# A change to a kernel

A Trainium2 kernel in Tile. Each change is traced through the code before it is run; then its result is given, and at the end why.

## The inputs

From the reference program:

~~~python
D_MODEL = 1024
BATCH = 1
SEQ = 512
DEPTH = 2
N_A = DEPTH // 2
N_B = DEPTH - N_A
CONV_WIDTH = 31
N_HEADS = 8
HEAD_DIM = 64
V_DIM = 2 * HEAD_DIM
QK_WIDTH = 2 * N_HEADS * HEAD_DIM
V_WIDTH = N_HEADS * V_DIM
N_BUCKETS = 32
MAX_DISTANCE = 128
Q_BLOCK = 128
N_EXPERTS = 16
N_GROUPS = 4
EXPERTS_PER_GROUP = N_EXPERTS // N_GROUPS
TOP_K = 2
D_EXPERT = 512
ALPHA = (2.0 * DEPTH) ** 0.25
BETA = (8.0 * DEPTH) ** -0.25
LN_EPS = 1e-5
kernel_name = "yoco_conformer_diffattn_grouped_moe"
_drawn_inputs = setup_inputs
def setup_inputs(seed: int = 0) -> dict:
    key = jax.random.key(seed)
    ks = jax.random.split(key, 32)
    nrm = jax.random.normal
    D, f32 = D_MODEL, jnp.float32
    w_kv_k = nrm(ks[9], (D, QK_WIDTH), f32) * D ** -0.5
    w_kv_v = nrm(ks[10], (D, V_WIDTH), f32) * D ** -0.5 * BETA
    return {
        "x": nrm(ks[0], (BATCH, SEQ, D), f32),
        "a_w_pw1": nrm(ks[1], (N_A, D, 2 * D), f32) * D ** -0.5,
        "a_b_pw1": 0.02 * nrm(ks[2], (N_A, 2 * D), f32),
        "a_w_dw": nrm(ks[3], (N_A, CONV_WIDTH, D), f32) * CONV_WIDTH ** -0.5,
        "a_b_dw": 0.02 * nrm(ks[4], (N_A, D), f32),
        "a_ln_g": 1.0 + 0.02 * nrm(ks[5], (N_A, D), f32),
        "a_ln_b": 0.02 * nrm(ks[6], (N_A, D), f32),
        "a_w_pw2": nrm(ks[7], (N_A, D, D), f32) * D ** -0.5 * BETA,
        "a_b_pw2": 0.02 * nrm(ks[8], (N_A, D), f32),
        "w_kv": jnp.concatenate([w_kv_k, w_kv_v], axis=1),
        "b_w_q": nrm(ks[11], (N_B, D, QK_WIDTH), f32) * D ** -0.5,
        "b_lambda": 0.1 * nrm(ks[12], (N_B, 4, HEAD_DIM), f32),
        "b_subln_g": 1.0 + 0.02 * nrm(ks[13], (N_B, V_DIM), f32),
        "b_w_o": nrm(ks[14], (N_B, V_WIDTH, D), f32) * V_WIDTH ** -0.5 * BETA,
        "rel_bias": 0.5 * nrm(ks[15], (N_BUCKETS, N_HEADS), f32),
        "ln_mix_g": 1.0 + 0.02 * nrm(ks[16], (DEPTH, D), f32),
        "ln_mix_b": 0.02 * nrm(ks[17], (DEPTH, D), f32),
        "ln_ffn_g": 1.0 + 0.02 * nrm(ks[18], (DEPTH, D), f32),
        "ln_ffn_b": 0.02 * nrm(ks[19], (DEPTH, D), f32),
        "router_w": nrm(ks[20], (D, N_EXPERTS), f32) * D ** -0.5,
        "router_bias": 0.01 * nrm(ks[21], (N_EXPERTS,), f32),
        "moe_w_gate": nrm(ks[22], (DEPTH, N_EXPERTS, D, D_EXPERT), f32) * D ** -0.5,
        "moe_w_up": nrm(ks[23], (DEPTH, N_EXPERTS, D, D_EXPERT), f32) * D ** -0.5,
        "moe_w_down": nrm(ks[24], (DEPTH, N_EXPERTS, D_EXPERT, D), f32) * D_EXPERT ** -0.5 * BETA,
    }
def setup_inputs(seed=0):
    import zlib
    import numpy as np
    out = dict(_drawn_inputs(seed))
    spreads = {}
    factors = {'a_b_pw1': 3.638, 'b_subln_g': 4.482}
    for name, (base, spread) in spreads.items():
        noise = np.random.default_rng([zlib.crc32(name.encode()), seed]).standard_normal(out[name].shape)
        drawn = base * np.exp(spread * noise) if base else spread * noise
        out[name] = __import__('jax').numpy.asarray(drawn.astype(out[name].dtype))
    for name, factor in factors.items():
        out[name] = (out[name] * factor).astype(out[name].dtype)
    return out
~~~

## The kernel

This version passes the check below. Parts that the changes do not touch are left out, as marked.

~~~python
import itertools
import math
from contextlib import ExitStack
import numpy as np
import concourse.bass as bass
import concourse.tile as tile
from concourse import mybir
from concourse._compat import with_exitstack
F32 = mybir.dt.float32
F32R = mybir.dt.float32r
F16 = mybir.dt.float16
I32 = mybir.dt.int32
AF = mybir.ActivationFunctionType
ALU = mybir.AluOpType
ET = mybir.EngineType
# ... lines 16 to 18 left out
P = 128
D = 1024
T = 512
NT = T // P
KC = D // P
TAPS = 31
HEADS = 8
E = 16
NG = 4
F = 512
# ... lines 29 to 32 left out
MAX_EXTRA = 7
FIRST = ((0, 0), (1, 0), (0, 1), (2, 0), (1, 1), (0, 2), (2, 1), (1, 2), (0, 3))
RAW = 4
# ... lines 36 to 49 left out
MID = 10
Y_BUFS = 1
# ... lines 52 to 55 left out
L_REL = 384
def shape_constants():
# ... lines 58 to 71 left out
    oh = np.zeros((33, L_REL), np.float32)
# ... lines 73 to 83 left out
    def add(self, eng, cost, fn, reads=(), writes=(), prio=0):
        i = len(self.todo)
        after = set()
        for k in reads:
            after.add(self.writer.get(k))
            self.readers.setdefault(k, set()).add(i)
        for k in writes:
            after.add(self.writer.get(k))
            after |= self.readers.pop(k, set())
            self.writer[k] = i
        after -= {None, i}
        self.todo.append((eng, cost, fn, after, (prio, i)))
# ... lines 96 to 103 left out
        free, ready = {}, [i for i in range(n) if not missing[i]]
# ... lines 105 to 123 left out
        self.tiles = tiles
# ... lines 125 to 131 left out
        self.get = get
# ... lines 133 to 136 left out
        self.buf, self.at = buf, 0
    def tile(self, shape):
        n = math.prod(shape[1:])
        v = self.buf[0:shape[0], self.at:self.at + n]
        self.at += n
        return v.rearrange("p (a b) -> p a b", b=shape[2]) if len(shape) == 3 else v
@with_exitstack
def trunk(ctx: ExitStack, tc, x, a_w_pw1, a_b_pw1, a_w_dw, a_b_dw, a_ln_g, a_ln_b, a_w_pw2, a_b_pw2,
# ... lines 145 to 148 left out
    V, A, G, S, PE = nc.vector, nc.scalar, nc.gpsimd, nc.sync, nc.tensor
    uid = [0]
    def nm(s):
        uid[0] += 1
        return f"{s}_{uid[0]}"
    cp = ctx.enter_context(tc.tile_pool(name="cp", bufs=1))
    ring = ctx.enter_context(tc.tile_pool(name="ring", bufs=1, reuse_waits="tile"))
    wide = ctx.enter_context(tc.tile_pool(name="wide", bufs=1, reuse_waits="tile"))
    pst = ExitStack()
    psum = {}
    def psum_plan(**tags):
        pst.close()
        p = pst.enter_context(tc.tile_pool(name=nm("ps"), bufs=1, space=PSUM, reuse_waits="tile"))
# ... lines 162 to 164 left out
    dr = ctx.enter_context(tc.tile_pool(name="dr", bufs=1, space=DRAM))
    def pbank(tag, shape):
        p, n = psum[tag]
        return p.tile(shape, F32, tag=tag, name=nm(tag), bufs=n)
    def bank(shape):
        return pbank("mm", shape)
# ... lines 171 to 173 left out
    nxt, under_way = {}, []
    home, far = (ring, "raw", RAW), (wide, "c", 4)
    ways = [[home]]
    def load(src, shape, queue=None):
        queue = queue or S
        way = ways[-1]
        way.append(way.pop(0))
        pool, tag, n = way[-1]
        raw = pool.tile(shape, F32, tag=tag, name=nm("raw"), bufs=n)
        to = [(raw[:, i], part) for i, part in enumerate(src)] if isinstance(src, (list, tuple)) else [(raw, src)]
        ins = [queue.dma_start(*t).ins for t in to]
        if len(under_way) >= IN_FLIGHT:
            for i in ins:
                tc.add_manual_dep(i, under_way[-IN_FLIGHT].name, mybir.DependencyInfo(
                    mybir.DependencyClass.Sync, mybir.DependencyReason.DATA), reason="loads under way")
        if queue is S:
            under_way.append(ins[-1])
        nxt["load"] = ins[-1]
        return raw
# ... lines 193 to 195 left out
    def two_parts(src):
        hi, lo = (ring.tile(list(src.shape), F32R, tag=t, name=nm(t), bufs=4) for t in ("hi", "lo"))
# ... lines 198 to 211 left out
    def dense_pieces(w, c0, get=piece):
# ... lines 213 to 215 left out
        PE.matmul(acc, sh, mh, start=first, stop=False)
        PE.matmul(acc, sh, ml, start=False, stop=False)
        return PE.matmul(acc, sl, mh, start=False, stop=last).ins
    xs = [dr.tile([T, D], F32, name=f"xs{i}") for i in range(2)]
    x1 = dr.tile([T, D], F32, name="x1")
    ys = [dr.tile([T, D], F32, name=f"ys{i}") for i in range(2)]
# ... lines 222 to 238 left out
    iota1 = cp.tile([P, P], F16, name="iota1")
    with tc.tile_pool(name="wide0", bufs=1, reuse_waits="tile", side="right") as ip:
# ... lines 241 to 245 left out
    V.tensor_scalar(tidp, tid, 1.0, None, op0=ALU.add)
    rb = cp.tile([P, E], F32, name="rb")
    def rstd_of(dst, var, n, scale=None, eps=EPS):
# ... lines 249 to 272 left out
    def transpose_tokens(dsts, src, strided, get=tbank):
# ... lines 274 to 294 left out
    def t4(name, shape, dt=F32):
        return cp.tile(shape, dt, tag=name, name=nm(name))
    def load_sigmoid(after):
        A.activation(cp.tile([P, 1], F32, tag="sgl", name=nm("sgl")), after, AF.Sigmoid)
    def route_tasks(plan, b, R, room):
# ... lines 300 to 330 left out
        last = len(done) == NT
# ... lines 332 to 348 left out
        V.tensor_scalar(pad, ips, 0.0, 4096.0, op0=ALU.is_equal, op1=ALU.mult)
        V.scalar_tensor_tensor(ix, ips, -1.0, pad, op0=ALU.add, op1=ALU.add)
    def select_tasks(plan, b, R, z, zk, banks, late):
# ... lines 352 to 368 left out
        if k == NT - 1:
            ips = R["pc"][:, NT, E:E + 1]
# ... lines 371 to 383 left out
        V.tensor_reduce(m1, g, axis=AX.X, op=ALU.add)
        V.reciprocal(m1, m1)
        V.tensor_scalar(m1, m1, 1.0 / ALPHA, None, op0=ALU.mult)
        V.tensor_tensor(g, g, m1.to_broadcast([P, NT, E]), op=ALU.mult)
# ... lines 388 to 398 left out
        V.tensor_scalar(nb, cnt, float(P), None, op0=ALU.is_gt)
# ... lines 400 to 403 left out
    def bring_forward(R, pool):
        def t(name, shape, dt=F32):
            return pool.tile(shape, dt, tag=name, name=nm(name), bufs=1)
        nb, n = R["nb"], E - MID
        over, sc, hot, h1, stay, pi = (t(k, [P, E]) for k in ("bfo", "bfs", "bfh", "bf1", "bfn", "bfp"))
        mx, has, at = t("bfx", [P, 1]), t("bfa", [P, 1]), slice(MID, MID + 1)
        V.tensor_scalar(sc, eidx, MID - .5, None, op0=ALU.is_gt)
        V.scalar_tensor_tensor(over, nb, 0.0, sc, op0=ALU.is_gt, op1=ALU.mult)
        V.tensor_scalar(sc, eidx, -1.0, float(E), op0=ALU.mult, op1=ALU.add)
        V.tensor_tensor(sc, sc, over, op=ALU.mult)
        V.tensor_reduce(mx, sc, axis=AX.X, op=ALU.max)
        V.scalar_tensor_tensor(hot, sc, mx[:, 0:1], over, op0=ALU.is_equal, op1=ALU.mult)
        V.tensor_scalar(has, mx, 0.0, None, op0=ALU.is_gt)
        V.tensor_copy(h1, hot)
        V.scalar_tensor_tensor(h1[:, at], hot[:, at], 1.0, has, op0=ALU.add, op1=ALU.subtract)
        V.tensor_scalar(stay, hot, -1.0, 1.0, op0=ALU.mult, op1=ALU.add)
        def change(a, k, tag):
            rest = list(a.shape[3:])
            full = [P, k, n] + rest
            m = lambda v: (v[:, None, MID:E, None] if rest else v[:, None, MID:E]).to_broadcast(full)
            old, new = t(tag + "o", [P, k, 1] + rest, a.dtype), t(tag + "n", [P, k, 1] + rest)
            prod = pool.tile([P, NT, P], F16, tag="oh", name=nm("prod"), bufs=3).rearrange("p a b -> p (a b)")
            prod = prod.bitcast(F32)[:, 0:math.prod(full[1:])]
            prod = prod.rearrange("p (b e k) -> p b e k", b=k, e=n) if rest else prod.rearrange("p (b e) -> p b e", b=k)
            G.tensor_copy(old, a[:, :, at])
            G.tensor_tensor(prod, a[:, :, MID:E], m(h1), op=ALU.mult)
            if rest:
                V.tensor_reduce(new[:, :, 0], prod.rearrange("p b e k -> p b k e"), axis=AX.X, op=ALU.add)
            else:
                V.tensor_reduce(new, prod, axis=AX.X, op=ALU.add)
            G.tensor_tensor(prod, old.to_broadcast(full), m(hot), op=ALU.mult)
            G.tensor_tensor(a[:, :, MID:E], a[:, :, MID:E], m(stay), op=ALU.mult)
            G.tensor_tensor(a[:, :, MID:E], a[:, :, MID:E], prod, op=ALU.add)
            G.tensor_copy(a[:, :, at], new)
        V.tensor_copy(pi, eidx)
        for a, k, tag in ((pi[:, None], 1, "bfi"), (nb[:, None], 1, "bfb"), (R["pos"], NT, "bfq"), (R["gp"], NT, "bfg")):
            change(a, k, tag)
# ... lines 441 to 447 stand in the diff
    def raw_pool(side=None):
        return tc.tile_pool(name=nm("raw"), bufs=1, reuse_waits="tile", **({"side": side} if side else {}))
    def moe(l, R, xsrc, ydst, more, order, pre, ahead):
        with ExitStack() as st:
            mp = st.enter_context(tc.tile_pool(name=f"moe{l}", bufs=2, reuse_waits="tile"))
            under_way.clear()
            ways.append([*order[2:4], order[-1], *order[4:], *order[:2]])
            st.callback(ways.pop)
            xg_bufs = {}
            def onehot(pcol):
                oh = mp.tile([P, NT, P], F16, tag="oh", name=nm("oh"), bufs=3)
# ... lines 459 to 471 stand in the diff
                V.tensor_tensor(sg[:, :n], t[:, :n], gps[:, :, 0], op=ALU.add)
                return sg
            def gather(ixcol, i):
                if i % 2 not in xg_bufs:
                    xg_bufs[i % 2] = mp.tile([P, D], F32, name=f"xg{i}_{l}", bufs=1)
                    G.memset(xg_bufs[i % 2], 0.0)
                xg = xg_bufs[i % 2]
                G.indirect_dma_start(out=xg, out_offset=None, in_=xsrc[:, :],
# ... lines 480 to 488 stand in the diff
                if isinstance(w, list):
                    return [r if isinstance(r, list) else parts(r) for r in w]
                v = w.rearrange("(p j) f -> p j f", j=KC)
                return [get(v[:, 4 * h:4 * h + 4], [P, 4, F]) for h in range(2)]
            def halves_out(w, get=piece):
                if isinstance(w, list):
                    return [parts(r.rearrange("p a b -> p (a b)").rearrange("p (j d) -> p j d", j=2)) for r in w]
                v = w.rearrange("(p j) d -> p j d", j=4)
                return [get(v[:, 2 * h:2 * h + 2], [P, 2, D]) for h in range(2)]
            def project(xh, xl, w, between=None):
                acc = bank([P, F])
                for h in range(2):
                    if h and between:
                        between()
                    for j in range(4):
                        k = 4 * h + j
                        wh, wl = w[h][j // 2]
                        mm3(acc, xh[:, k], xl[:, k], wh[:, j % 2], wl[:, j % 2], k == 0, k == KC - 1)
                return acc
            def gated(w, xT, between=None, sg=None):
                g = project(*xT, halves_in(w), between)
                if sg is None:
                    sg = mp.tile([P, F], F32, tag="sg", name=nm("sg"), bufs=1)
                A.activation(sg, g, AF.Silu)
                return sg
            def product(w, xT, sg):
                u = project(*xT, halves_in(w))
                V.tensor_tensor(sg, sg, u, op=ALU.mult)
                return sg
            def turned(hh):
                hT = mp.tile([P, 4, P], F32R, tag="hTh", name=nm("hTh"), bufs=1)
                hL = mp.tile([P, 4, P], F32R, tag="hTl", name=nm("hTl"), bufs=1)
                hv = hh.rearrange("t (p j) -> t j p", j=4)
                pt = tbank([P, 4, P])
                for j in range(4):
                    PE.transpose(pt[:, j], hv[:, j], ident)
                split(hT, hL, pt)
                return hT, hL
            def new_y():
                return mp.tile([P, D], F32, tag="y", name=nm("y"), bufs=Y_BUFS)
# ... lines 529 to 534 stand in the diff
                        wh, wl = wdp[h][j]
                        k = 2 * h + j
# ... lines 537 to 548 stand in the diff
                for k, e in enumerate(es):
                    if e not in ohs:
                        ohs[e] = onehot(R["pos"][:, :, e:e + 1])
                    for b in range(NT):
                        PE.matmul(ips[:, k:k + 1], ohs[e][:, b], tidp[:, b:b + 1], start=(b == 0), stop=(b == NT - 1))
                t = slot_rows(ips, len(es))
                for k, e in enumerate(es):
                    rows[e] = t[:, k:k + 1]
            def find(es, ohs):
                fps = tbank([P, len(es), 4])
                for k, e in enumerate(es):
                    for b in range(NT):
                        PE.matmul(fps[:, k], ohs[e][:, b], R["gp"][:, b, MID if e == "mid" else e], start=(b == 0),
# ... lines 562 to 567 stand in the diff
            def extra_block(j):
                def t(name, shape, dt=F32):
                    return mp.tile(shape, dt, tag=name, name=nm(name), bufs=1)
                nb = R["nb"]
                pre3 = mp.tile([P, NT, P], F16, tag="oh", name=nm("pre3"), bufs=3)
                pre3 = pre3.rearrange("p a b -> p (a b)").bitcast(F32).rearrange("p (a b) -> p a b", a=E)
                V.tensor_tensor(pre3, eidx[:, None, :].to_broadcast([P, E, E]),
                                eidx[:, :, None].to_broadcast([P, E, E]), op=ALU.is_lt)
                V.tensor_tensor(pre3, pre3, nb[:, None, :].to_broadcast([P, E, E]), op=ALU.mult)
                pre = t("pre", [P, E])
                V.tensor_reduce(pre, pre3, axis=AX.X, op=ALU.add)
                pin = t("pin", [P, E])
                V.tensor_tensor(pin, pre, nb, op=ALU.add)
                s1 = t("ovs1", [P, E])
                V.tensor_scalar(s1, pre, float(j), None, op0=ALU.is_le)
                hot = t("ovhot", [P, E])
                V.scalar_tensor_tensor(hot, pin, float(j), s1, op0=ALU.is_gt, op1=ALU.mult)
                ev = t("ovev", [P, 1])
                V.tensor_tensor(s1, hot, R["pi"], op=ALU.mult)
# ... lines 587 to 593 stand in the diff
                V.tensor_tensor(s1, s1, hot, op=ALU.mult)
                off = t("ovoff", [P, 1])
                V.tensor_reduce(off, s1, axis=AX.X, op=ALU.add)
                hot_b = hot[:, None, :].to_broadcast([P, NT, E])
                w3 = t("ovw3", [P, NT, E])
                pj = t("ovpj", [P, NT, 1])
                V.tensor_tensor(w3, R["pos"], hot_b, op=ALU.mult)
                V.tensor_reduce(pj, w3, axis=AX.X, op=ALU.add)
                V.tensor_scalar(pj, pj, off[:, 0:1], None, op0=ALU.subtract)
                gj = t("ovgj", [P, NT, 3], F16)
                gj32 = t("ovgj32", [P, NT, 3])
                for k in range(3):
                    V.tensor_tensor(w3, R["gp"][:, :, :, k], hot_b, op=ALU.mult)
                    V.tensor_reduce(gj32[:, :, k:k + 1], w3, axis=AX.X, op=ALU.add)
                V.tensor_copy(gj, gj32)
                oh = onehot(pj)
                ips = tbank([P, 1])
                gps = tbank([P, 1, 3])
                for b in range(NT):
# ... lines 613 to 634 stand in the diff
                if pre:
                    return [pre.pop(0), pre.pop(0) if pre else
                            load(w[l, e].rearrange("(p j) f -> p j f", j=KC)[:, 4:8], [P, 4, F])]
                if e < MID:
                    return w[l, e]
                if e not in at:
                    at[e] = nc.values_load(R["pii"][0:1, e:e + 1], engines=(ET.SP,), min_val=0, max_val=E - 1)
                v = weights_of(at[e])[k]
                if e > MID:
                    return v
# ... lines 645 to 651 stand in the diff
                ohs[e] = onehot(R["pos"][:, :, e:e + 1])
            sg[0] = gated(weight(0, 0), xT[0])
            find_rows([0, 2, 3], ohs)
            for e in range(E):
                if e + 1 < E:
                    xT[e + 1] = transposed(ahd[e + 1])
                for i in range(e + 2, min(e + 4, E)):
                    if e == MID and i == e + 3:
                        ahd["mid"] = gather(rows["mid"], i)
                    elif i in rows and i not in ahd:
                        ahd[i] = gather(rows[i], i)
                turned_x = nxt["low"]
                with tc.issue_after(nxt["hot"]) if e == 0 else ExitStack():
                    hh, hT = product(weight(1, e), xT[e], sg[e]), []
                for i in groups.get(e, ()):
                    if i == "mid":
                        beyond = mp.tile([P, NT, 1], F32, tag="mid", name=nm("mid"), bufs=1)
                        V.tensor_scalar(beyond, R["pos"][:, :, MID:MID + 1], -float(P), None, op0=ALU.add)
# ... lines 670 to 672 left out
                if e + 1 < E:
                    sg[e + 1] = gated(weight(0, e + 1), xT[e + 1], lambda: hT.append(turned(hh)))
                else:
                    hT.append(turned(hh))
                if e == 0:
                    with tc.issue_after(turned_x):
                        route_gates(R)
                        find([0, 2, 3], ohs)
                if e in groups:
                    find(groups[e], ohs)
# ... lines 683 to 703 stand in the diff
        layer_norm(r, g_bc, b_bc, EPS / ALPHA ** 2)
        return r
    def out_norm(l, st):
        p = st.enter_context(tc.tile_pool(name=f"on{l}", bufs=1, reuse_waits="tile"))
        return vec_bc(p, ln_ffn_g[l], f"gf{l}"), vec_bc(p, ln_ffn_b[l], f"bf{l}")
    def split_tasks(plan, hi, lo, src, n, hk, lk, sk, low="V", prio=0, lprio=None):
        now = lambda t: t[:] if isinstance(t, Later) else t
        plan.add("ACT", n / 1120 + .03, lambda: A.activation(now(hi), src, AF.Copy), sk, [hk], prio)
        name, eng, cost = dict(V=("DVE", V, n / 930 + .05), G=("POOL", G, n / 435 + .1))[low]
        plan.add(name, cost,
            lambda: eng.tensor_tensor(now(lo), src, now(hi).bitcast(F32), op=ALU.subtract), sk + [hk], [lk],
            prio if lprio is None else lprio)
    def rows_out(plan, l, b, z, zk, acc, turned, logit, rx, norm, last=False):
        add = plan.add
        zs = [slice(512 * n, 512 * (n + 1)) for n in range(2)]
        for n in range(2):
            add("DVE", .6, lambda n=n: V.scalar_tensor_tensor(
                z[:, zs[n]], z[:, zs[n]], ALPHA, acc[n][0], op0=ALU.mult, op1=ALU.add), [acc[n][1]], [(zk, n)])
        for n in range(2):
# ... lines 723 to 727 left out
            add("ACT", .5, lambda n=n, pt=pt: A.activation(norm[rx][:, 4 * n:4 * n + 4], pt, AF.Copy), [pk, "late"],
                [(rx, n)])
        pl, lk = logit
        def logits():
            for j in range(KC):
                PE.matmul(pl, norm[rx][:, j], rterms[l][0][:, j], start=(j == 0), stop=(j == KC - 1))
        add("PE", .9, logits, [(rx, 0), (rx, 1)], [lk], 1)
# ... lines 735 to 762 left out
        for to, prio in ((xs[l], 0), (ys[l], 2)):
# ... lines 764 to 770 left out
    def first_parts(plan, pieces):
        for i in range(2):
            for u in range(4):
                def part(k, u=u, i=i):
                    if not u and not k:
                        raw_of[i], pieces[i] = pieces[i], []
                    if u % 2 == 0 and not k:
                        pieces[i].append([ring.tile([P, 2, 512], F32R, tag=t, name=nm(t), bufs=4) for t in ("hi", "lo")])
                    hi, lo = (t[:, u % 2] for t in pieces[i][u // 2])
                    src = raw_of[i][:, u]
# ... lines 781 to 787 left out
    sb0, sb1, sm0, sm1 = ExitStack(), ExitStack(), ExitStack(), ExitStack()
    m0_stack, ma_stack, mb_stack = ExitStack(), ExitStack(), ExitStack()
    more0 = [None, (sm0.enter_context(raw_pool("right")), "b", 2), (sm0.enter_context(raw_pool("right")), "d", 4)]
    m0 = m0_stack.enter_context(tc.tile_pool(name="m0", bufs=1, reuse_waits="tile"))
    xl, xh = (Halves([more0[2][0].tile([P, 4, T], F32R, tag="d", name=nm(s), bufs=4) for _ in range(2)])
              for s in ("xl", "xh"))
    xt = [m0.tile([P, D], F32, name=f"xt{b}") for b in range(NT)]
    ma = ma_stack.enter_context(tc.tile_pool(name="m0a", bufs=1, reuse_waits="tile"))
# ... lines 796 to 800 left out
    hh = [ma.tile([P, T + TAPS - 1], F32R, name=nm("hh")) for _ in range(2)]
# ... lines 802 to 805 left out
    raws = [ring.tile([P, 2048], F32, tag="raw", name=nm("raw"), bufs=RAW) for _ in range(4)]
# ... lines 807 to 811 left out
    sums = cp.tile([P, 4, E], F32, name="gsum")
# ... lines 813 to 822 left out
    add = plan.add
    rx, rbk = range(NT), range(8)
    def load_task(dst, src, key, cost, prio=0, reads=()):
# ... lines 826 to 833 left out
    rw, gb, gc = slab.tile([P, KC, E]), slab.tile([4 * KC, P]), slab.tile([P, 4 * KC])
# ... lines 835 to 848 left out
    for i, (dst, src) in enumerate([
            (vr[0:16], col(a_b_pw1[0])), (vr[16:24], col(a_b_dw[0])), (vr[24:32], col(a_ln_g[0])),
            (vr[32:40], col(a_ln_b[0])), (vr[40:41], b_subln_g), (vr[41:49], col(ln_ffn_g[0])),
            (vr[49:57], col(ln_ffn_b[0]))]):
# ... lines 853 to 907 left out
    def w1_parts(i):
        s = i % 4
        for u in range(2):
            hi, lo = (t[s][u].rearrange("p (k c) -> p k c", k=KC) for t in (his, los))
            if i < 2:
                raw, key = raws[s].rearrange("p (u k c) -> p u k c", u=2, k=KC)[:, u], [("half", i, u), ("raw", s)]
            else:
                raw, key = raws[s].rearrange("p (k c) -> p k c", k=KC)[:, :, P * u:P * (u + 1)], [("raw", s)]
# ... lines 916 to 991 left out
    def conv(c, segs):
# ... lines 993 to 995 left out
        at, w = None, 0
        for si, seg in enumerate(segs):
# ... lines 998 to 1000 left out
            if eng == "P":
# ... lines 1002 to 1027 left out
                else:
                    to = next(cv_bank)
# ... lines 1030 to 1032 left out
            elif eng == "V":
                to = at[1] if at and at[0] == "bk" else next(cv_bank)
                for v in range(w, w + n):
# ... lines 1036 to 1041 left out
                    else:
                        src = y[c] if at[0] == "y" else bk[at[1]]
# ... lines 1044 to 1047 left out
            else:
                for v in range(w, w + n):
                    if at is None:
                        add("ACT", .71, lambda v=v: A.activation(y[c], h[:, c, v:v + T], AF.Identity,
                                                                scale=wT[:, c, v:v + 1], bias=bias),
                            hk + wk + ["vt"], [("y", c)], 2)
                        at = ("y", c)
                    else:
                        p = np_[0] % 3
                        np_[0] += 1
                        add("ACT", .61, lambda v=v, p=p: A.activation(prod[p], h[:, c, v:v + T], AF.Copy,
                                                                     scale=wT[:, c, v:v + 1]), hk + wk,
# ... lines 1060 to 1099 left out
    def change():
        ma_stack.close()
        mb = mb_stack.enter_context(tc.tile_pool(name="m0b", bufs=1, reuse_waits="tile"))
        more0[0] = (sm0.enter_context(raw_pool("right")), "a", 2)
        late.update(g=mb.tile([P, D], F32, name="g0"), b=mb.tile([P, D], F32, name="b0"))
        late.update({("rx", i): mb.tile([P, KC, P], F32, name=nm("rxT")) for i in range(2)})
# ... lines 1106 to 1144 left out
    R = {}
# ... lines 1146 to 1151 left out
    for b in rx:
# ... lines 1153 to 1160 left out
        if b >= 2:
            for c in {2: (0, 1, 2), 3: (3,)}[b]:
                select_tasks(plan, c, R, xt[c], ("xt", c), [(v4(bk[n]), ("bk", n)) for n in range(2)], late)
    first0 = []
    def order0():
        return [home] * RAW + [more0[0]] * 2 + [more0[1]] * 2 + [far] * 4 + [more0[2]] * 3
    def first_load(i):
        pool, tag, n = order0()[i % 15]
        raw = pool.tile([P, 4, F], F32, tag=tag, name=nm("raw"), bufs=n)
        m, e = FIRST[i // 2]
        w = (moe_w_gate, moe_w_up, moe_w_down)[m][0, e]
        if m < 2:
            S.dma_start(raw, w.rearrange("(p j) f -> p j f", j=KC)[:, 4 * (i % 2):4 * (i % 2) + 4])
        else:
            S.dma_start(raw.rearrange("p a b -> p (a b)").rearrange("p (j d) -> p j d", j=2),
                        w.rearrange("(p j) d -> p j d", j=4)[:, 2 * (i % 2):2 * (i % 2) + 2])
        first0.append(raw)
    far_keys = [[(t, s, u) for u in range(2)] for t in ("hi", "lo") for s in (2, 3)]
    where = [[("raw", s)] for s in range(4)] + [[("a", i)] for i in range(2)] \
        + [[("y", c) for c in range(4 * i, 4 * i + 4)] for i in range(2)] + far_keys \
        + [[(t, c) for t in ("sh", "sl") for c in range(4 * i, 4 * i + 4)] for i in (1, 0, 1)]
    for i in range(17):
        if i == 15:
            first_parts(plan, first0)
        add("SP", 2.91, lambda i=i: first_load(i), ["late"] * (i >= 4) + ["xT0"] * (12 <= i < 15),
            where[i % 15] + ["order"], 0)
    with tc.manual_schedule(engines={ET.PE, ET.DVE, ET.Activation, ET.Pool, ET.SP}):
        plan.run()
    psum_plan(mm=6, tp=2)
    mb_stack.close()
    m0_stack.close()
    qk_w = dict(kT=w_kv[:, 0:D], qT=b_w_q[0])
    ahead0 = []
# ... lines 1194 to 1200 stand in the diff
    spv, spk = raw_pool("right"), raw_pool("right")
    spv, spk = (sm1.enter_context(p) for p in (spv, spk))
    more1 = [(spv, "b", 2), (spk, "a", 2)]
    vv = [spv.tile([P, NT, 512], F32, tag="b", name=nm("vv"), bufs=2) for _ in range(2)]
    kq = [spk.tile([P, 2, 2, T], F32, tag="a", name=nm("kq"), bufs=2) for _ in range(2)]
# ... lines 1206 to 1211 stand in the diff
    cb = cst_.enter_context(tc.tile_pool(name="cmb0", bufs=1, reuse_waits="tile"))
    xa = [cb.tile([P, KC, P], F32, name=nm("xa")) for _ in range(2)]
    raws = nxt["wv"] + [ring.tile([P, 2048], F32, tag="raw", name=nm("raw"), bufs=RAW) for _ in range(2)]
    his, los = slots(wide)
    psum_plan(all=8)
    bk = [pbank("all", [P, 512]) for _ in range(8)]
# ... lines 1218 to 1220 left out
    add = plan.add
    TP, PO, MM = 4, 5, (6, 7)
    def flat(t):
        n = len(t.shape)
        return t if n == 2 else t.rearrange({3: "p a b -> p (a b)", 4: "p a b c -> p (a b c)"}[n])
    def out_piece(w, c0, hf):
        return lambda raw: S.dma_start(v4(raw), w[:, c0:c0 + 512].rearrange("(h j p) c -> h p j c", h=2, p=P)[hf])
    def qk_piece(name, j):
        def get(raw):
            dst = raw.rearrange("p (m k c) -> p m k c", m=2, k=KC)
            v = qk_w[name].rearrange("(k p) (m c) -> m p k c", p=P, m=2)
            for m in range(2):
                S.dma_start(dst[:, m], v[m][:, :, P * j:P * (j + 1)])
        return get
    pieces = [("V", 0, 0), ("V", 0, 1), ("K", 0), ("Q", 0), ("K", 1), ("Q", 1), ("V", 1, 0), ("V", 1, 1),
              ("K", 2), ("Q", 2), ("K", 3), ("Q", 3), ("O", 0, 0), ("O", 0, 1), ("O", 1, 0), ("O", 1, 1)]
    slot = {p: i % 4 for i, p in enumerate(pieces)}
    def weight_load(p):
        s = slot[p]
        get = {"V": lambda: out_piece(w_kv, D + 512 * p[1], p[2]), "O": lambda: out_piece(b_w_o[0], 512 * p[1], p[2]),
               "K": lambda: qk_piece("kT", p[1]), "Q": lambda: qk_piece("qT", p[1])}[p[0]]()
        add("SP", 2.91, lambda: get(flat(raws[s])), [], [("raw", s)])
    def weight_parts(p, low):
        s = slot[p]
        for u in range(2):
            v = slice(1024 * u, 1024 * (u + 1))
            split_tasks(plan, his[s][u], los[s][u], flat(raws[s])[:, v], 1024, ("hi", s, u), ("lo", s, u),
                        [("raw", s)], low[u], 3)
    def w_keys(p, u):
# ... lines 1250 to 1259 stand in the diff
        weight_load(pieces[i])
        weight_parts(pieces[i], W_LOW[2 * i:2 * i + 2])
    for b in rx:
        r = ob[b].rearrange("p a b -> p (a b)")
        okeys = [("ob", b, j) for j in range(4)]
        st = cp.tile([P, 2, 6], F32, tag="ln_st", name=nm("ln_st"), bufs=4)
# ... lines 1266 to 1273 left out
        add("DVE", 1.4, stats, okeys, [("nr", b)])
        add("POOL", .5, lambda rs=rs: G.tensor_tensor(rs, rs, mhalf[:, 0:1], op=ALU.pow), [], [("nr", b)])
        add("DVE", .07, lambda rs=rs, mv=mv, nr=nr: V.scalar_tensor_tensor(
            nr, mv[:, 0:1], -1.0, rs, op0=ALU.mult, op1=ALU.mult), [], [("nr", b)])
        for n in range(2):
# ... lines 1279 to 1282 left out
            add("ACT", .71, lambda hv=hv, rs=rs, nr=nr: A.activation(hv, hv, AF.Identity, scale=rs[:, 0:1],
                                                                    bias=nr[:, 0:1]),
                [("nr", b)], okeys[2 * n:2 * n + 2])
# ... lines 1286 to 1288 left out
            add("PE", .43, turn, okeys[2 * n:2 * n + 2], [pk])
# ... lines 1290 to 1303 left out
    def change():
# ... lines 1305 to 1308 left out
        at = ats.enter_context(tc.tile_pool(name="m1a", bufs=1, reuse_waits="tile"))
# ... lines 1310 to 1335 left out
    def qk_proj(j):
        for i, (name, sc) in enumerate((("K", 1.0), ("Q", 0.125))):
            for m in range(2):
                acc = mm_bank()
# ... lines 1340 to 1346 left out
                add("ACT", .5, lambda i=i, m=m, acc=acc, sc=sc: A.activation(kq[j % 2][:, i, m], bk[acc], AF.Copy,
                                                                            scale=sc),
# ... lines 1349 to 1412 left out
    def attend(j, rows=tuple(reversed(rx))):
# ... lines 1414 to 1439 left out
    def change_x():
        xst.close()
        ot = xst.enter_context(tc.tile_pool(name="m1o", bufs=1, side="right", reuse_waits="tile"))
        late["oh"] = [ot.tile([P, KC, P], F32R, name=nm("oTh")) for _ in range(2)]
        late["ol"] = [ot.tile([P, KC, P], F32R, name=nm("oTl")) for _ in range(2)]
        late.update(g=ot.tile([P, D], F32, name="g1"), b=ot.tile([P, D], F32, name="b1"))
        late["rx"] = ot.tile([P, KC, P], F32, name="rxT1")
# ... lines 1447 to 1452 left out
    def turned_out(i):
        q = i % 2
        for h0, nh in ((0, 4), (4, 2), (6, 2)):
# ... lines 1456 to 1463 left out
            add("ACT", .1 + .1 * nh, lambda hs=hs, pt=pt: A.activation(late["oh"][q][:, hs], pt, AF.Copy,
                                                                      scale=sub[:, 0:1]),
# ... lines 1466 to 1494 left out
    R = {}
    pick_room(plan, R, more1, ["bias"])
    for b in (3, 2, 1, 0):
        route_tasks(plan, b, R, bk[PO][:, 288:288 + 2 * E * (NT + 1)].rearrange("p (a b) -> p a b", b=2 * E))
        select_tasks(plan, b, R, Later(lambda b=b: zt(b)), ("z", b), [(v4(bk[n]), ("bk", n)) for n in range(2)], late)
    first1 = []
    def first_load(i):
        pool, tag, n = order1()[i % 13]
        raw = pool.tile([P, 4, F], F32, tag=tag, name=nm("raw"), bufs=n)
        m, e = FIRST[i // 2]
        w = (moe_w_gate, moe_w_up, moe_w_down)[m][1, e]
        if m < 2:
            S.dma_start(raw, w.rearrange("(p j) f -> p j f", j=KC)[:, 4 * (i % 2):4 * (i % 2) + 4])
        else:
            S.dma_start(raw.rearrange("p a b -> p (a b)").rearrange("p (j d) -> p j d", j=2),
                        w.rearrange("(p j) d -> p j d", j=4)[:, 2 * (i % 2):2 * (i % 2) + 2])
        first1.append(raw)
    def order1():
        return [more1[0], more1[1], home, home, home, home, more1[1], more1[0]] + [far] * 4 + [more1[2]]
    where = [[("vv", 0, b) for b in rx], [("kq", 0, a, m) for a in range(2) for m in range(2)]] \
        + [[("raw", s)] for s in range(4)] + [[("kq", 1, a, m) for a in range(2) for m in range(2)],
                                              [("vv", 1, b) for b in rx]] + far_keys \
        + [["bias"], [("p", m, i) for m in range(2) for i in range(2)]]
    where.pop(12)
    for i in range(15):
        if i == 13:
            first_parts(plan, first1)
        add("SP", 2.91, lambda i=i: first_load(i), ["xT0"] * (i == 12), where[i % 13] + ["order"], 1)
    with tc.manual_schedule(engines={ET.PE, ET.DVE, ET.Activation, ET.Pool, ET.SP}):
        plan.run()
    ats.close()
# ... lines 1526 to 1542 stand in the diff
                          for t, sh in (("st", [P, 2, 6]), ("mv", [P, 2]), ("rs", [P, 1]), ("nr", [P, 1])))
        rk = [("r", b, n) for n in range(2)]
        def stats(r=r, st=st, mv=mv, rs=rs):
            for n in range(2):
                V.bn_stats(st[:, n], r[:, 512 * n:512 * (n + 1)])
            V.bn_aggr(mv, st)
            V.tensor_scalar(rs, mv[:, 1:2], EPS / ALPHA ** 2, None, op0=ALU.add)
        add("DVE", 1.4, stats, rk, [("nr", b)], 0)
        add("POOL", .5, lambda rs=rs: G.tensor_tensor(rs, rs, mhalf[:, 0:1], op=ALU.pow), [], [("nr", b)], 0)
        add("DVE", .07, lambda rs=rs, mv=mv, nr=nr: V.scalar_tensor_tensor(
            nr, mv[:, 0:1], -1.0, rs, op0=ALU.mult, op1=ALU.mult), [], [("nr", b)], 0)
        for n in range(2):
            rv = r[:, 512 * n:512 * (n + 1)]
            add("ACT", .71, lambda rv=rv, rs=rs, nr=nr: A.activation(rv, rv, AF.Identity, scale=rs[:, 0:1],
                                                                    bias=nr[:, 0:1]), [("nr", b)], [rk[n]])
            for k, (e, op) in enumerate(zip(LAST[2 * b + n], (ALU.mult, ALU.add))):
                name, eng, cost = dict(V=("DVE", V, .6), G=("POOL", G, 1.2))[e]
                add(name, cost, lambda rv=rv, n=n, k=k, eng=eng, op=op: eng.tensor_tensor(
                    rv, rv, gb[:, k, 512 * n:512 * (n + 1)], op=op), [], [rk[n]], 1)
        for n in range(2):
            c = slice(512 * n, 512 * (n + 1))
            add("SP", .73, lambda b=b, r=r, c=c: S.dma_start(out[0, P * b:P * (b + 1), c], r[:, c]), [rk[n]], [], 1)
    with tc.manual_schedule(engines={ET.PE, ET.DVE, ET.Activation, ET.Pool, ET.SP}):
        plan.run()
    sb1.close()
# ... lines 1568 to 1573 left out
def kernel(**inputs):
# ... lines 1575 to 1579 left out
    for name in _INS + ["cst", "relhot"]:
        a = np.ascontiguousarray({"cst": cst, "relhot": relhot}[name] if name in ("cst", "relhot") else inputs[name])
        arrays[f"in_{name}"] = a
        args.append(nc.dram_tensor(f"in_{name}", a.shape, mybir.dt.from_np(a.dtype), kind="ExternalInput").ap())
    args.append(nc.dram_tensor("out", (1, T, D), F32, kind="ExternalOutput").ap())
# ... lines 1585 to 1588 left out
~~~

## The check

Each version is built for the chip and then run in the instruction-level simulator with its race detector on. The run must end, and the outputs must be finite and agree with the reference within bounds. A version can fail by a data race, a semaphore race, a deadlock, NaN or inf, wrong values, a read of memory that it has not written, or a refusal by the build. The simulator fills memory that was never written with NaN and refuses most reads of bytes that still belong to an earlier tile. Tile gives a tile its slot at its first write; tiles of one tag take their slots in the order in which the code first writes them, while other ready work may be reordered; a deadlock over slots is found when the kernel is built.

## Change 1, to the kernel above

~~~diff
--- before.py
+++ after.py
@@ -441,7 +441,8 @@
         V.tensor_tensor(nb[:, at], nb[:, at], has, op=ALU.subtract)
         nx, nxi, pii = t("bfr", [P, 2]), t4("nxi", [P, 2], I32), t4("pii", [P, E], I32)
         V.tensor_reduce(nx[:, 0:1], nb, axis=AX.X, op=ALU.add)
-        V.tensor_copy(nx[:, 1:2], has)
+        V.tensor_tensor(nx[:, 1:2], nx[:, 0:1], has, op=ALU.add)
+        V.tensor_scalar(nx[:, 1:2], nx[:, 1:2], 0.0, None, op0=ALU.is_gt)
         V.tensor_copy(nxi, nx)
         V.tensor_copy(pii, pi)
         R.update(nxi=nxi, pi=pi, pii=pii, has=has)
@@ -459,13 +460,13 @@
                 nxt["hot"] = V.tensor_tensor(oh, iota1[:, None, :].to_broadcast([P, NT, P]),
                                              pcol.to_broadcast([P, NT, P]), op=ALU.is_equal).ins
                 return oh
-            def slot_rows(ips, n):
+            def slot_rows(ips, n, tag="ix", bufs=8):
                 pad = mp.tile([P, 4], F32, tag="pad", name=nm("pad"))
-                ix = mp.tile([P, 4], I32, tag="ix", name=nm("ix"), bufs=8)
+                ix = mp.tile([P, 4], I32, tag=tag, name=nm(tag), bufs=bufs)
                 rows_of(ix[:, :n], pad[:, :n], ips)
                 return ix
-            def slot_gates(gps, n):
-                sg = mp.tile([P, 4], F32, tag="sgate", name=nm("sgate"), bufs=8)
+            def slot_gates(gps, n, tag="sgate", bufs=8):
+                sg = mp.tile([P, 4], F32, tag=tag, name=nm(tag), bufs=bufs)
                 t = mp.tile([P, 4], F32, tag="sgt", name=nm("sgt"))
                 V.tensor_scalar(t[:, :n], gps[:, :, 2], 2.0 ** -24, None, op0=ALU.mult)
                 V.scalar_tensor_tensor(t[:, :n], gps[:, :, 1], 2.0 ** -12, t[:, :n], op0=ALU.mult, op1=ALU.add)
@@ -480,9 +481,10 @@
                                      in_offset=bass.IndirectOffsetOnAxis(ap=ixcol, axis=0),
                                      bounds_check=T - 1, oob_is_err=False)
                 return xg
-            def transposed(xg):
-                xh = mp.tile([P, KC, P], F32R, tag="xgh", name=nm("xgh"))
-                xl = mp.tile([P, KC, P], F32R, tag="xgl", name=nm("xgl"))
+            def new_xt():
+                return [mp.tile([P, KC, P], F32R, tag=t, name=nm(t)) for t in ("xgh", "xgl")]
+            def transposed(xg, to=None):
+                xh, xl = to or new_xt()
                 transpose_tokens(lambda h, pt: split(xh[:, 4 * h:4 * h + 4], xl[:, 4 * h:4 * h + 4], pt), xg, True)
                 return xh, xl
             def halves_in(w, get=piece):
@@ -529,6 +531,13 @@
             def expert_out(wd, hT, hL, ixcol, gcol, y=None):
                 wdp = halves_out(wd)
                 y = new_y() if y is None else y
+                accs = product_out(wdp, hT, hL)
+                for n in range(2):
+                    A.activation(y[:, n * 512:(n + 1) * 512], accs[n], AF.Copy, scale=gcol)
+                G.indirect_dma_start(out=ydst[:, :], out_offset=bass.IndirectOffsetOnAxis(ap=ixcol, axis=0),
+                                     in_=y, in_offset=None, bounds_check=T - 1, oob_is_err=False,
+                                     compute_op=ALU.add)
+            def product_out(wdp, hT, hL):
                 accs = [bank([P, 512]) for _ in range(2)]
                 for h in range(2):
                     for j in range(2):
@@ -537,12 +546,36 @@
                         for n in range(2):
                             c = slice(n * 512, (n + 1) * 512)
                             mm3(accs[n], hT[:, k], hL[:, k], wh[:, 0, c], wl[:, 0, c], k == 0, k == 3)
+                return accs
+            def last_out(wd, hT, hL, gcol):
+                wdp = halves_out(wd)
+                ways.append([home])
+                with tc.issue_after(nxt["load"]):
+                    sums = [load([ydst[P * b:P * (b + 1)] for b in (2 * i, 2 * i + 1)], [P, 2, D]) for i in range(2)]
+                    for get in ahead:
+                        get(load)
+                ways.pop()
+                oh = ring.tile([P, 2, 512], F32R, tag="hi", name=nm("to"), bufs=4)[:, 0].rearrange("p (b t) -> p b t", b=NT)
+                for b in range(NT):
+                    V.tensor_scalar(oh[:, b], iota1, R["last"][:, b:b + 1], None, op0=ALU.is_equal)
+                accs = product_out(wdp, hT, hL)
+                yh, yl = (ring.tile([P, 2, 512], F32R, tag=t, name=nm(t), bufs=4) for t in ("hi", "lo"))
                 for n in range(2):
-                    gated_sum = A.activation(y[:, n * 512:(n + 1) * 512], accs[n], AF.Copy, scale=gcol).ins
-                G.indirect_dma_start(out=ydst[:, :], out_offset=bass.IndirectOffsetOnAxis(ap=ixcol, axis=0),
-                                     in_=y, in_offset=None, bounds_check=T - 1, oob_is_err=False,
-                                     compute_op=ALU.add)
-                return gated_sum
+                    A.activation(yh[:, n], accs[n], AF.Copy, scale=gcol)
+                    V.scalar_tensor_tensor(yl[:, n], accs[n], gcol, yh[:, n].bitcast(F32), op0=ALU.mult,
+                                           op1=ALU.subtract)
+                def add_last(dsts=None):
+                    out = []
+                    for b in range(NT):
+                        src = sums[b // 2][:, b % 2]
+                        out.append(dsts[b] if dsts else src)
+                        for n in range(2):
+                            acc, c = bank([P, 512]), slice(512 * n, 512 * (n + 1))
+                            PE.matmul(acc, oh[:, b], yh[:, n], start=True, stop=False)
+                            PE.matmul(acc, oh[:, b], yl[:, n], start=False, stop=True)
+                            V.tensor_tensor(out[-1][:, c], src[:, c], acc, op=ALU.add)
+                    return out
+                return add_last
             rows, gate = {}, {}
             def find_rows(es, ohs):
                 ips = tbank([P, len(es)])
@@ -562,6 +595,9 @@
                                   stop=(b == NT - 1))
                 t, ix = slot_gates(fps, len(es)), slot_rows(fps[:, :, 3], len(es))
                 for k, e in enumerate(es):
+                    if e == E - 1:
+                        for b in range(NT):
+                            V.tensor_scalar(R["last"][:, b:b + 1], fps[:, k, 3:4], -float(P * b), None, op0=ALU.add)
                     gate[e] = t[:, k:k + 1]
                     rows.setdefault(e, ix[:, k:k + 1])
             xT, ohs = {}, {}
@@ -587,7 +623,7 @@
                 V.tensor_reduce(ev, s1, axis=AX.X, op=ALU.add)
                 ei = t("ovei", [P, 1], I32)
                 V.tensor_copy(ei, ev)
-                er = nc.values_load(ei[0:1, 0:1], engines=(ET.SP,), min_val=0, max_val=E - 1)
+                er = nc.values_load(ei[0:1, 0:1], engines=(ET.Activation,), min_val=0, max_val=E - 1)
                 V.tensor_scalar(s1, pre, -float(P), float(P * (j + 1)), op0=ALU.mult, op1=ALU.add)
                 V.scalar_tensor_tensor(s1[:, MID:MID + 1], R["has"], float(P), s1[:, MID:MID + 1], op0=ALU.mult,
                                        op1=ALU.add)
@@ -613,22 +649,29 @@
                     PE.matmul(ips, oh[:, b], tidp[:, b:b + 1], start=(b == 0), stop=(b == NT - 1))
                 for b in range(NT):
                     PE.matmul(gps[:, 0], oh[:, b], gj[:, b], start=(b == 0), stop=(b == NT - 1))
-                ix = slot_rows(ips, 1)
-                sg = slot_gates(gps, 1)
-                xg = gather(ix[:, 0:1], E + j)
+                ix = slot_rows(ips, 1, "ovix", 1)
+                sg = slot_gates(gps, 1, "ovsg", 1)
+                xg = gather(ix[:, 0:1], MID + 3)
                 return dict(er=er, ix=ix[:, 0:1], sg=sg[:, 0:1], xg=xg)
             def weights_of(er):
                 return [w[l, bass.ds(er, 1)].rearrange("o a b -> (o a) b") for w in (moe_w_gate, moe_w_up, moe_w_down)]
-            def run_block(blk, w):
-                xt_, y = transposed(blk["xg"]), new_y()
-                hh = product(w[1], xt_, gated(w[0], xt_, sg=y[:, 0:F]))
+            def run_block(blk, w, xt):
+                transposed(blk["xg"], xt)
+                y = new_y()
+                hh = product(w[1], xt, gated(w[0], xt, sg=y[:, 0:F]))
                 expert_out(w[2], *turned(hh), blk["ix"], blk["sg"], y)
-            def run_extra(j):
+            def run_extra(j, xt):
+                n_ovf = nc.values_load(R["nxi"][0:1, 0:1], min_val=0, max_val=MAX_EXTRA)
                 with tc.If(n_ovf > j):
                     blk = extra_block(j)
-                    run_block(blk, weights_of(blk["er"]))
+                    for k, w in enumerate(weights_of(blk["er"])):
+                        v = w.rearrange("(p j) d -> p j d", j=4 if k == 2 else KC)
+                        for i, raw in enumerate(kept[k]):
+                            n = raw.shape[1]
+                            A.dma_start(raw, v[:, n * i:n * (i + 1)])
+                    run_block(blk, kept, xt)
                     if j + 1 < MAX_EXTRA:
-                        run_extra(j + 1)
+                        run_extra(j + 1, xt)
             at, kept = {}, []
             def weight(k, e):
                 w = (moe_w_gate, moe_w_up, moe_w_down)[k]
@@ -645,7 +688,8 @@
                 kept.append((halves_out if k == 2 else halves_in)(v, load))
                 return kept[-1]
             groups = {1: [1, 4, 5], 2: [6, 7], 3: [8, 9], 5: [10, 11], 7: [12, 13], 9: [14, 15, "mid"]}
-            sg, sums = {}, []
+            sg = {}
+            R["last"] = t4("last", [P, NT])
             xT[0], rows[1] = (R["xT0"][:, 0], R["xT0"][:, 1]), R["ix1"]
             ahd = {1: gather(rows[1], 1)}
             for e in (0, 2, 3):
@@ -683,21 +727,19 @@
                 if e == 2:
                     with tc.issue_after(turned_x):
                         bring_forward(R, mp)
-                sums.append(expert_out(weight(2, e), *hT[0], rows[e], gate[e]))
+                if e < E - 1:
+                    expert_out(weight(2, e), *hT[0], rows[e], gate[e])
+                else:
+                    add_last = last_out(weight(2, e), *hT[0], gate[e])
                 if e == MID:
                     under_way.clear()
-                    n_mid = nc.values_load(R["nxi"][0:1, 1:2], min_val=0, max_val=1)
-                    with tc.If(n_mid > 0):
-                        run_block(dict(ix=rows["mid"], sg=gate["mid"], xg=ahd["mid"]), kept)
-            n_ovf = nc.values_load(R["nxi"][0:1, 0:1], min_val=0, max_val=MAX_EXTRA)
-            ways.append([home])
-            with tc.issue_after(nxt["load"]):
-                for get in ahead:
-                    get(load)
-            ways[-1] = list(more)
-            run_extra(0)
-            ways.pop()
-            return sums[-1]
+                    some = nc.values_load(R["nxi"][0:1, 1:2], min_val=0, max_val=1)
+                    with tc.If(some > 0):
+                        xt = new_xt()
+                        run_block(dict(ix=rows["mid"], sg=gate["mid"], xg=ahd["mid"]), kept, xt)
+                        run_extra(0, xt)
+                    under_way.clear()
+            return add_last
     def combine(pool, ysrc, tb, g_bc, b_bc):
         r = pool.tile([P, D], F32, tag="cr", name=nm("cr"), bufs=4)
         S.dma_start(r, ysrc[P * tb:P * (tb + 1)])
@@ -1194,7 +1236,7 @@
     for hf in range(2):
         ahead0.append(lambda get, hf=hf: nxt.setdefault("wv", []).append(
             get(w_kv[:, D:D + 512].rearrange("(h j p) c -> h p j c", h=2, p=P)[hf], [P, 4, 512])))
-    moe(0, R, xs[0], ys[0], more0, order0(), first0, ahead0)
+    add_last = moe(0, R, xs[0], ys[0], more0, order0(), first0, ahead0)
     op = sb0.enter_context(tc.tile_pool(name="on0", bufs=1, reuse_waits="tile"))
     gf, bf = (op.tile([P, D], F32, name=nm("gbf")) for _ in range(2))
     sm0.close()
@@ -1206,6 +1248,7 @@
     obs, xst, cst_, ats = ExitStack(), ExitStack(), ExitStack(), ExitStack()
     obp = obs.enter_context(tc.tile_pool(name="m1v", bufs=1, side="right", reuse_waits="tile"))
     ob = [obp.tile([P, HEADS, P], F32, name=f"ob{i}") for i in rx]
+    add_last([t.rearrange("p a b -> p (a b)") for t in ob])
     xp = xst.enter_context(tc.tile_pool(name="m1x", bufs=1, side="right", reuse_waits="tile"))
     xh = xp.tile([P, KC, T], F32R, name="xh1")
     xl = xp.tile([P, KC, T], F32R, name="xl1")
@@ -1250,10 +1293,6 @@
         return [(t, slot[p], u) for t in ("hi", "lo")]
     for i, p in enumerate(pieces[:2]):
         weight_parts(p, W_LOW[2 * i:2 * i + 2])
-    for b in rx:
-        r = ob[b].rearrange("p a b -> p (a b)")
-        okeys = [("ob", b, j) for j in range(4)]
-        add("SP", 1.46, lambda b=b, r=r: S.dma_start(r, ys[0][P * b:P * (b + 1)]), [], okeys)
     for k, (t, v) in enumerate(((gf, ln_ffn_g), (bf, ln_ffn_b))):
         add("SP", 1.46, lambda t=t, v=v: S.dma_start(t, v[0][None, :].to_broadcast([P, D])), [], ["gb" + str(k)])
     for i in (2, 3):
@@ -1526,17 +1565,14 @@
     psum_plan(mm=6, tp=2)
     xst.close()
     obs.close()
-    last_sum = moe(1, R, xs[1], ys[1], more1, order1(), first1, ())
+    add_last = moe(1, R, xs[1], ys[1], more1, order1(), first1, ())
     gb = far[0].tile([P, 2, D], F32, tag=far[1], name=nm("gb"), bufs=far[2])
-    with tc.issue_after(last_sum):
+    with tc.issue_after(nxt["load"]):
         for k, v in enumerate((ln_ffn_g, ln_ffn_b)):
-            A.dma_start(gb[:, k], v[1][None, :].to_broadcast([P, D]))
+            S.dma_start(gb[:, k], v[1][None, :].to_broadcast([P, D]))
+    rows = add_last()
     plan = Plan()
     add = plan.add
-    cb = sb1.enter_context(tc.tile_pool(name="cmb1", bufs=1, reuse_waits="tile"))
-    rows = [cb.tile([P, D], F32, name=f"cr{b}") for b in rx]
-    for b in rx:
-        add("SP", 1.46, lambda b=b: S.dma_start(rows[b], ys[1][P * b:P * (b + 1)]), [], [("r", b, n) for n in range(2)])
     for b in rx:
         r = rows[b]
         st, mv, rs, nr = (cp.tile(sh, F32, tag="ln_" + t, name=nm("ln_" + t), bufs=4)
~~~

### Trace

1. Hunks in order.
 - `bring_forward`: `nx[:, 1:2]` becomes `(nx0 + has) > 0`.
 - `slot_rows`/`slot_gates`: tag and bufs become parameters.
 - `new_xt` is split out of `transposed` (tags `xgh`, `xgl`).
 - `expert_out` is split into `product_out` plus a scatter.
 - New `last_out`/`add_last`: ring tags `raw`, `hi`, `lo`, banks `mm`, and a reader of `R["last"]`.
 - `find` writes `R["last"]` for expert 15.
 - `extra_block`: `er` is loaded on Activation, tags are `ovix`, `ovsg`, and the gather index is `MID + 3`.
 - `run_block`/`run_extra`: they take `xt` and refill `kept` with `A.dma_start`.
 - The main loop nests the extras in the MID `If`.
 - Callers: `add_last` fills `ob` in layer 0 and the `sums` tiles in layer 1; the `ys` loads and `cmb1` go away; `gb` loads move to SP.

2. Condition `some`. `nx0` is the sum of `nb` after `has` was subtracted at MID. With has=1 and nx0=0 it is 1; with has=0 and nx0=2 it is 1; with both 0 it is 0. The conversion to int gives 0 or 1, inside `max_val=1`. When has=0 the mid block now runs too. Does it add garbage? has=0 means `over` is zero for every e ≥ 10, so expert MID has no position above 128. `beyond` then has no match in `iota1`, the gates are 0, and the row is 0-1+4096, which the bounds check drops. The gather leaves old finite rows in `xg`, which was memset. No contribution arises.

3. Gather buffers. `gather(..., MID + 3)` has i=13, buffer 1. At e=10, `transposed(ahd[11])` reads buffer 1 first, then `ahd["mid"] = gather(rows["mid"], 13)` writes it. Buffer 0 holds expert 12, gathered at e=9. Extras overwrite buffer 1 after `transposed(blk["xg"], xt)` of the preceding block. At e=11, i=13 is gathered anew. Index E+j would have alternated onto buffer 0 and lost row block 12; 13 does not.

4. `xgh`/`xgl`, two slots. At the `If`, `xT[11]` is live (its `product` comes at e=11) and `xT[10]` is finished. `xt` takes the free slot. All nested levels write that same `xt`, each after the previous level's reads. After the `If` it is released, so `xT[12]` finds a free slot at e=11 before `product(weight(1, 11), ...)`. No cycle. `sg[11]` holds the one `sg` slot, but `run_block` passes `sg=y[:, 0:F]`, so it asks for no second one.

5. `kept`. Shapes: gate and up raws are `[P,4,F]`, n=4, `v` is `[P,8,F]`, slices 0:4 and 4:8. Down raws are `[P,2,D]`, n=2, j=4, slices 0:2 and 2:4. All match. `run_block(blk, kept, xt)` goes through `isinstance(w, list)` and splits again. The refill is a write after the previous block's splits on tracked tiles, so the waits are made. The register `er` sits on Activation and the DMA is issued by `A`, so engine and register agree. A DMA from ACT is hardware-generated, with no cast here.

6. Nested `values_load` of `nxi`: it is written well before (e=2) and lives in `cp`. At level j only `n_ovf > j` uses it. Seven levels are traced; whether registers suffice depends on the allocator, but each value is dead after its comparison.

7. Extras moved to e=10. They need `pos`, `gp`, `nb`, `pi`, `has`, all set at e=2. `oh` has 3 buffers; the one-hots for 14, 15 and "mid" were last read by `find(groups[9], ohs)` at e=9. `ovix`/`ovsg` have one buffer; level j+1 writes after level j's scatter has read `ovix` and its activations have read `ovsg`. The extras thereby ask for no `ix` slot beside the rows for 11 to 15. Their growth is a few dozen bytes.

8. `under_way` is cleared before and after the `If`, so no manual edge spans it.

9. `R["last"]`. `groups[9]` is [14, 15, "mid"], so at k=1 `e == E - 1` holds and four columns get fps3 - 128b. fps3 is token+1, or 0 for an empty slot, as `rows_of` decodes it. Token 300: fps3=301, b=2 gives 45; token 300 is column 44 of block 2. Is `iota1` 1-based? Its line is left out, but `extra_block` subtracts 128 from position 129 to hit the first slot, and `beyond` does likewise, so it counts 1 to 128. Column 44 matches 45. Empty: 0, -128, -256, -384 match nothing. The scalar is fp32 and the output F32R. Layer 1 rewrites the `cp` slot only after layer 0's reads.

10. `hi`/`lo` slots in `last_out`. `halves_out(wd)` makes two pieces per raw: 4 `hi` and 4 `lo`, filling both tags. Then `oh` is a fifth `hi`, written before `product_out` in code order. Does it deadlock? `oh` waits for the first `wd` piece to be released by PE matmuls. Those need the four splits (traced before `oh` on DVE) and `hT` (turned earlier); none needs `oh`. DVE waits on PE, PE does not wait on later DVE work. `yh` and `yl` take later slots, after the accumulators. No cycle.

11. `raw` slots. `ways.append([home])`: `sums` takes two, `ahead` two, of RAW=4. `[P,2,D]` is 2048 elements, the tile size. SP order: expert 15's down load, then sums and wv, by `issue_after(nxt["load"])`. The sums loads read `ydst` after expert 14's and every extra's accumulating scatter; Tile tracks the DRAM tile, and the skill's DMA page asks for exactly a completion wait. Scatter 14 needs nothing behind these loads on SP.

12. The sum itself. `yh = acc*gate` on ACT; `yl = acc*gate - yh` on DVE, ordered by `yh`, so the two engines never read one PSUM bank together; n=0 and n=1 are separate banks. One PSUM input on DVE. `matmul(acc, oh[:, b], yh[:, n])`: stationary [slot, token], moving [slot, 512], output [token, 512] in one bank, both operands F32R. start/stop are on the two matmuls in order. Eight accumulators rotate over 6 `mm` banks.

13. Lifetimes after `moe` closes `mp`: `add_last` reads `oh`, `yh`, `yl`, `sums`, all ring. In layer 0 it is called before `psum_plan(all=8)`, so `bank` still finds `mm`. It is also before the two new `raw` tiles and `slots(wide)`, whose writes wait for its reads. `ob` is fully written: 4 blocks times two 512 halves, replacing the removed loads. Stats read `ob` with no earlier plan writer for `okeys`, yet the DVE writes precede them in trace.

14. Layer 1: `rows = add_last()` returns in-place `[P, D]` views of `sums`; the plan uses `r[:, ...]` and stores them. `gb` is issued on SP after the sums load, matching the engine of `nxt["load"]`. `("r", b, n)` has no plan writer ahead of the stats, but the DVE adds are traced before.

15. Weighing. No step led to a fault. The riskiest new access is `oh` taking a fifth `hi` slot ahead of `product_out`; it is closed because those matmuls depend on nothing that `oh` blocks. Register use of nested `values_load` and the unseen pool total remain as small doubts. The forecast is that the version ends with values within bounds.

Verdict before the run: it passes the check (chance of passing: 77 in 100).

### Result

The version passed the check.

## Why change 1 passed

A near version deadlocked:

~~~text
DeadlockException: Deadlock detected!
Tile raw_702_4316 (needed by I-4231, BassTileConditionalBlock from kernel.py::665) is waiting for a slot of tag 'raw' of pool 'ring' (bufs=4); only 2 of that tag's slots are held (by raw_606_3883, raw_631_3993), but this control-flow block can't start until as many are free as its body uses.
If the tiles on a line above must be live at the same time, raise bufs= for their tag or give some of them another tag.
  line 1618, in kernel: with tile.TileContext(nc) as tc:
~~~

From that version to this one:

~~~diff
--- before.py
+++ after.py
@@ -624,5 +624,5 @@
                 ei = t("ovei", [P, 1], I32)
                 V.tensor_copy(ei, ev)
-                er = nc.values_load(ei[0:1, 0:1], engines=(ET.SP,), min_val=0, max_val=E - 1)
+                er = nc.values_load(ei[0:1, 0:1], engines=(ET.Activation,), min_val=0, max_val=E - 1)
                 V.tensor_scalar(s1, pre, -float(P), float(P * (j + 1)), op0=ALU.mult, op1=ALU.add)
                 V.scalar_tensor_tensor(s1[:, MID:MID + 1], R["has"], float(P), s1[:, MID:MID + 1], op0=ALU.mult,
@@ -665,5 +665,10 @@
                 with tc.If(n_ovf > j):
                     blk = extra_block(j)
-                    run_block(blk, weights_of(blk["er"]), xt)
+                    for k, w in enumerate(weights_of(blk["er"])):
+                        v = w.rearrange("(p j) d -> p j d", j=4 if k == 2 else KC)
+                        for i, raw in enumerate(kept[k]):
+                            n = raw.shape[1]
+                            A.dma_start(raw, v[:, n * i:n * (i + 1)])
+                    run_block(blk, kept, xt)
                     if j + 1 < MAX_EXTRA:
                         run_extra(j + 1, xt)
@@ -731,9 +736,7 @@
                     some = nc.values_load(R["nxi"][0:1, 1:2], min_val=0, max_val=1)
                     with tc.If(some > 0):
-                        ways.append([home])
                         xt = new_xt()
                         run_block(dict(ix=rows["mid"], sg=gate["mid"], xg=ahd["mid"]), kept, xt)
                         run_extra(0, xt)
-                        ways.pop()
                     under_way.clear()
             return add_last
~~~

The riskiest place is weight staging inside `with tc.If(some > 0):`, where `run_extra` now nests up to `MAX_EXTRA` levels in the middle of the expert stream.

The near version ran `run_block(blk, weights_of(blk["er"]), xt)` under `ways.append([home])`. Each gate, up and down half then went through `load` and asked for a new tile of tag `raw` in pool `ring`. The message states the deciding rule: a control-flow block "can't start until as many are free as its body uses". Of 4 slots 2 were held, by `raw_606_3883` and `raw_631_3993`, so at most 2 were free and the block that the message places at line 665, `with tc.If(n_ovf > j):`, could not start. Which loads those two tiles are is not printed; likely they are weights already loaded outside the block.

The passing version requests no new `raw` tile in the body. `A.dma_start(raw, v[:, n * i:n * (i + 1)])` refills the six tiles in `kept`, which exist before the block, and `run_block(blk, kept, xt)` takes the list branch of `halves_in` and `halves_out`. The slices fit: 0:4 and 4:8 for gate and up, 0:2 and 2:4 for down. Tile orders each refill after the previous block's reads. The deadlock arose in the build, so no program of the near version reached a chip.

The trace in hindsight. The forecast was right. Step 5 decided most of it: it checked that `kept` is refilled in place, with matching shapes, and that register and queue are both on Activation. It treated this as a data hazard only. Step 4 counted the `xgh` and `xgl` slots at the `If`, but the rule on free slots before a conditional block starts was never tested for tag `raw`, so why the body must avoid fresh `raw` tiles stayed unsaid. Step 9 inferred the contents of `iota1` from other uses, and step 10's count of four `hi` pieces rests on the left-out body of `piece`. The pass settles, for build and simulator, the doubts about registers of the nested `values_load` and about pool space.

To carry over. When work that stages weights moves into a Tile conditional block, count the slots of each tag that the whole body requests, nested blocks included, against those still held outside when it must start. Refilling tiles already held asks for no new slot.
